# A change to a kernel

A Trainium2 kernel in Tile. Each change is traced through the code before it is run; then its result is given, and at the end why.

## The inputs

From the reference program:

~~~python
D_MODEL = 1024
BATCH = 1
SEQ = 256
DEPTH = 2
HEAD_DIM = 64
A_HEADS = 8
A_KV_HEADS = 2
A_GROUP = A_HEADS // A_KV_HEADS
A_WINDOW = 128
A_BLOCK = 128
A_BAND_BLOCKS = 3
B_HEADS = 8
GRID_W = 64
B_MAX_ROWS = 8
B_WIN_C = 16
B_QBLOCK_C = 16
B_KBAND_C = 32
FFN_HIDDEN = -(-8 * D_MODEL // (3 * 256)) * 256
ROPE_THETA = 10000.0
EPS = 1e-6
NEG = -1e30
A_Q_W = A_HEADS * HEAD_DIM
A_KV_W = A_KV_HEADS * HEAD_DIM
B_W = B_HEADS * HEAD_DIM
IN_WIDTHS = [A_Q_W, A_KV_W, A_KV_W, B_W, B_W, B_W, D_MODEL, D_MODEL]
IN_COLS = sum(IN_WIDTHS)
IN_SPLITS = np.cumsum(IN_WIDTHS)[:-1].tolist()
N_HEADS_A = 8
HEAD_DIM_A = 64
D_A = N_HEADS_A * HEAD_DIM_A
ATTN_PATTERNS = ((128, 1), (512, 4), (2048, 16))
ATTN_BLOCK = 128
NUM_BUCKETS = 32
MAX_DISTANCE = 2048
N_HEADS_M = 4
HEAD_DIM_M = 128
D_M = N_HEADS_M * HEAD_DIM_M
CONV_K = 4
MLSTM_CHUNK = 128
P_IN = 3 * D_A + 2 * D_M
D_FF = 2816
N_EXPERTS = 8
TOP_K = 2
D_FF_E = 3584
N_DENSE = (DEPTH + 1) // 2
N_MOE = DEPTH // 2
def setup_inputs(seed=0):
    out = dict(first_inputs(seed))
    for name, value in second_inputs(seed + 1).items():
        if name != "x":
            out[name + "_2"] = value
    return out
def setup_inputs(seed=0):
    import zlib
    import numpy as np
    out = dict(_drawn_inputs(seed))
    spreads = {}
    factors = {'attn_norm_g': 7.415,
     'q_norm_a': 8.0,
     'k_norm_a': 8.0,
     'sink_a': 8.0,
     'q_norm_b': 8.0,
     'k_norm_b': 8.0,
     'rel_bias_b': 2.836,
     'rel_bias_2': 3.507,
     'b_gate_2': 8.0,
     'conv_b_2': 8.0,
     'm_norm_g_2': 25.453,
     'router_b_2': 8.0}
    for name, (base, spread) in spreads.items():
        noise = np.random.default_rng([zlib.crc32(name.encode()), seed]).standard_normal(out[name].shape)
        drawn = base * np.exp(spread * noise) if base else spread * noise
        out[name] = __import__('jax').numpy.asarray(drawn.astype(out[name].dtype))
    for name, factor in factors.items():
        out[name] = (out[name] * factor).astype(out[name].dtype)
    return out
~~~

## The kernel

This version passes the check below. Parts that the changes do not touch are left out, as marked.

~~~python
import contextlib
import math
import numpy as np
import concourse.bass as bass
import concourse.tile as tile
from concourse import mybir
# ... lines 7 to 12 stand in the diff
S, D, NL, FF, FE, NE = 256, 1024, 2, 2816, 3584, 8
NEG = -1e30
ALPHA = (2.0 * NL) ** 0.25
TWO_PI = 2.0 * math.pi
MAGIC = 12582912.0
_BUFS = {
    "raw": 4, "wh": 5, "wl": 5, "s2": 24, "bc": 2, "tiny": 40, "mm": 4, "ax": 4,
# ... lines 20 to 26 stand in the diff
_BESIDE = 1
_POOL = 2
_EVERY = 10
_EXTRA = ["0", "1", "2", "s2"]
_LEAD = 4
_GROUPS = 1
_COLS = {}
def _constants():
    p = np.arange(128)
    cols = {}
    cols["ident"] = np.eye(128)
    cols["inv"] = np.tile((10000.0 ** (-np.arange(32, dtype=np.float64) / 32))[None, :], (128, 1))
    key = np.arange(S)[None, :]
    far = np.where(np.abs(key[:, :128] + 128 - p[:, None]) <= 128, 0.0, NEG)
    cols["mask"] = np.concatenate([far.T, np.zeros((128, 128)), far], axis=1)
    low = p[None, :] <= p[:, None]
    cols["cmask"] = np.where(low, 0.0, NEG)
    cols["cmaskT"] = np.where(low.T, 0.0, NEG)
    cols["upper"] = (p[:, None] <= p[None, :]).astype(float)
    cols["supper"] = (p[:, None] < p[None, :]).astype(float)
    cols["ones"] = np.ones((128, 128))
    cols["iota"] = np.tile(p[None, :] + 1.0, (128, 1))
    cols["fold"] = (p[:, None] % 8 == np.arange(8)[None, :]).astype(float)
    cols["rev8"] = np.tile((8.0 - np.arange(8))[None, :], (128, 1))
    at = 0
# ... lines 52 to 80 left out
class Weights:
    def __init__(self):
        self.pieces, self.parts = [], []
        self.size = {}
    def add(self, blocks, w, e):
        name = "wpre" if e is None else "wexp"
        per, sub = 2048 // w, 1024 // w
        for i in range(0, len(blocks), per):
            part = blocks[i : i + per]
            n = len(part)
            key = (name, e)
            at = self.size.get(key, 0)
            self.size[key] = at + 128 * n * w
            for j in range(0, n, sub):
                self.parts.append((len(self.pieces), j, min(sub, n - j)))
            self.pieces.append((name, e, at, n, w, part))
class Stream:
    def __init__(self, k, order, e=None):
        self.k, self.order, self.e = k, order, e
        self.used = self.split = self.loaded = self.over = 0
        self.raw, self.ready = {}, {}
        self.to_pool = 0
        self.done, self.held, self.lead = -1, True, _AHEAD
        self.slots, last, used = [], {}, {}
        ring, many = ["raw"] * _BUFS["raw"], {"raw": _BUFS["raw"], "s2": _GROUPS}
        wide = e is None
        for i, piece in enumerate(order.pieces):
            if wide and piece[0] == "wexp":
                ring, wide = _EXTRA + ring + ["bc"], False
            if i == len(order.pieces) - 12:
                ring = [a for a in ring if a != "bc"]
            a = ring.pop(0)
            ring.append(a)
            used[a] = used.get(a, -1) + 1
            slot = a, used[a] % many.get(a, 1)
            self.slots.append((a, last.get(slot, -1)))
            last[slot] = i
    def room(self, a, n, w):
        k = self.k
        if a == "raw":
            return [k.tl(k.ring, "raw", [128, n, w])], n
        if a == "bc":
            return [k.row(1024).rearrange("p (n w) -> p n w", w=w) for _ in range(2)], 1024 // w
        if a == "s2":
            return [k.s2(1, 512) for _ in range(n)], 1
        at = 2048 * int(a)
        return [k.wide[:, at : at + n * w].rearrange("p (n w) -> p n w", w=w)], n
    def load(self, upto):
        k = self.k
        while self.loaded < len(self.order.pieces) and (self.loaded < upto or self.slots[self.loaded][1] <= self.done):
            if self.held and self.slots[self.loaded][0] == "bc":
                return
            name, e, at, n, w, _ = self.order.pieces[self.loaded]
            size = 128 * n * w
            a = self.slots[self.loaded][0]
            if name == "wpre":
                src = k.io[name][at : at + size].rearrange("(p n c) -> p n c", p=128, n=n)
            else:
                e = self.e if e < 0 else e
                src = k.io[name][bass.ds(e, 1), at : at + size].rearrange("o (p n c) -> (o p) n c", p=128, n=n)
            tiles, per = self.room(a, n, w)
            for i, raw in enumerate(tiles):
                k.nc.sync.dma_start(raw, src[:, per * i : per * i + per])
            self.raw[self.loaded] = tiles, per
            self.loaded += 1
    def ahead(self, upto):
        k = self.k
        nc = k.nc
        parts = self.order.parts
        while self.split < min(upto, len(parts)):
            p, j, m = parts[self.split]
            e = self.order.pieces[p][1]
            self.load(p + 1)
            (tiles, per), w = self.raw[p], self.order.pieces[p][4]
            wh = k.tl(k.ring, "wh", [128, m, w], F32R)
            wl = k.tl(k.ring, "wl", [128, m, w], F32R)
# ... lines 157 to 159 left out
            for i in range(0, m, step):
                h, l = wh[:, i : i + step], wl[:, i : i + step]
                raw = tiles[(j + i) // per][:, (j + i) % per : (j + i) % per + step]
                nc.scalar.copy(h, raw)
                engine.tensor_tensor(l, raw, h.bitcast(F32), op=ALU.subtract)
            self.ready[self.split] = [(wh[:, i], wl[:, i]) for i in range(m)]
            self.split += 1
            if self.split == len(parts) or parts[self.split][0] != p:
# ... lines 168 to 177 left out
class Transposed:
    def __init__(self, k, make):
        self.k, self.make = k, make
        self.tiles = None
        self.gens, self.r, self.rh = {}, [None, None], [None, None]
    def parts(self):
        if self.tiles is None:
            k = self.k
            self.tiles = [k.tl(k.keep, tag, [128, 8, S], F32R) for tag in ("xTh", "xTl")]
        return self.tiles
    def feed(self, t, n):
        self.gens[t, n] = None
        self.gens[t, n] = self.k.go(self.make(t, n, self))
    def cut(self, t, n, src):
        hi, lo = (a[:, 4 * n : 4 * n + 4, 128 * t : 128 * t + 128] for a in self.parts())
        self.k.split_T(lambda i: src[:, 128 * i : 128 * i + 128], 4, hi, lo)
    def all(self):
        self.k.finish(*self.gens.values())
    def __call__(self, t, k):
        self.k.finish(self.gens[t, k // 4])
        hi, lo = self.parts()
        return hi[:, k, 128 * t : 128 * t + 128], lo[:, k, 128 * t : 128 * t + 128]
class Kernel:
    def __init__(self, tc, io, upto="all", orders=None):
        self.tc, self.nc, self.io = tc, tc.nc, io
# ... lines 203 to 205 left out
        self.order = self.orders[0]
        self.stream = None if self.dry else Stream(self, self.order)
        self.uid = 0
        self.ev = 0
        self.side = []
    def tl(self, pool, tag, shape, dt=F32):
        self.uid += 1
        if self.dry:
            return _Nothing()
        return pool.tile(list(shape), dt, tag=tag, name=f"{tag}_{self.uid}", bufs=_BUFS.get(tag, 1))
    def s2(self, *shape, dt=F32):
        return self.tl(self.work, "s2", [128, *shape], dt)
    def row(self, *shape):
        return self.tl(self.work, "bc", [128, *shape])
    def tiny(self, *shape):
        return self.tl(self.small, "tiny", [128, *shape])
    def ax(self, *shape):
        return self.tl(self.psum, "ax", [128, *shape])
    def mm(self, *shape):
        return self.tl(self.psum, "mm", [128, *shape])
    def c(self, name):
        a, b = _COLS[name]
        return self.cst[:, a:b]
    def bcast_row(self, dst, src, queue=None):
        (queue or self.nc.gpsimd).dma_start(dst, src.partition_broadcast(128))
    def go(self, gen):
        self.side.append(gen)
        self.step(gen)
        return gen
    def step(self, gen):
        try:
            next(gen)
        except StopIteration:
            self.side.remove(gen)
    def tick(self):
        for g in list(self.side):
            if g in self.side:
                self.step(g)
    def wait(self, name):
        for _ in range(_WAIT[name]):
            yield
    def until(self, *gens):
        while any(g in self.side for g in gens):
            yield
    def finish(self, *gens):
        for g in gens:
            while g in self.side:
                self.tick()
    def begin(self, blocks, w=512, e=None):
        if self.dry:
            self.order.add(blocks, w, e)
    def parts(self, n, w=512):
        sub = 1024 // w
        for j in range(0, n, sub):
            m = min(sub, n - j)
            yield j, ([(_Nothing(), _Nothing())] * m if self.dry else self.stream.next())
# ... lines 262 to 264 left out
    def mac(self, out, x, w, first, last):
        nc = self.nc
        (xh, xl), (wh, wl) = x, w
        nc.tensor.matmul(out, xh, wh, start=first, stop=False)
        nc.tensor.matmul(out, xh, wl, start=False, stop=False)
        nc.tensor.matmul(out, xl, wh, start=False, stop=last)
    def project(self, lhs, nk, cols, done, k0=0, w=512, outer=0):
# ... lines 272 to 274 left out
        def part(t, j, blocks):
            if out[t] is None:
                out[t] = self.mm(w)
            for i, b in enumerate(blocks):
# ... lines 279 to 285 left out
        gen = self.parts(nk, w)
        for _ in range(inner):
            j, blocks = next(gen)
# ... lines 289 to 291 left out
        rest = list(gen)
# ... lines 293 to 297 left out
    def project_T(self, xT, arr, l, c0, done):
        nc = self.nc
        self.begin([(128 * k, [(arr, (l,), c0, 512)]) for k in range(8)])
        out = [self.mm(2, S) for _ in range(2)]
        xT.all()
        hi, lo = xT.parts()
        for j, blocks in self.parts(8):
            for c in range(4):
                o = out[c // 2][:, c % 2]
                z = slice(128 * c, 128 * c + 128)
                for i, (wh, wl) in enumerate(blocks):
                    k = j + i
                    kw = dict(skip_group_check=True)
# ... lines 311 to 318 left out
    def evac(self, dst, src):
        nc = self.nc
        self.ev += 1
        if self.ev % 2:
            nc.scalar.copy(dst, src)
        else:
            nc.vector.tensor_copy(dst, src)
    def rstd(self, ss, shape, scale, eps):
        nc = self.nc
        r = self.tiny(*shape)
# ... lines 329 to 332 left out
    def split_T(self, src, n, hi, lo, scale=None):
        nc = self.nc
        ps = self.ax(n, 128)
        for i in range(n):
            nc.tensor.transpose(ps[:, i], src(i), self.c("ident"))
        if scale is None:
            nc.scalar.copy(hi, ps)
            nc.vector.tensor_tensor(lo, ps, hi.bitcast(F32), op=ALU.subtract)
        else:
            nc.scalar.activation(hi, ps, AF.Copy, scale=scale)
            nc.vector.scalar_tensor_tensor(lo, ps, scale, hi.bitcast(F32), op0=ALU.mult, op1=ALU.subtract)
    def to_T(self, src, n, dst):
        nc = self.nc
        ps = self.ax(n, 128)
        for i in range(n):
            nc.tensor.transpose(ps[:, i], src(i), self.c("ident"))
        self.evac(dst, ps)
    def plain(self, t, n, xT):
        z = slice(512 * n, 512 * n + 512)
        yield
        xT.cut(t, n, self.x[t][:, z])
    def scaled(self, g):
        ss = [self.tiny(2) for _ in range(2)]
        def f(t, n, xT):
            nc = self.nc
# ... lines 358 to 364 stand in the diff
                r = self.tl(self.small, "rms", [128, 2])
                nc.gpsimd.tensor_tensor(s[:, 0:1], s[:, 0:1], s[:, 1:2], op=ALU.add)
                nc.gpsimd.tensor_scalar(s[:, 0:1], s[:, 0:1], 1.0 / D, 1e-6, op0=ALU.mult, op1=ALU.add)
                nc.gpsimd.tensor_tensor(r[:, 0:1], s[:, 0:1], self.mhalf, op=ALU.pow)
                nc.gpsimd.tensor_scalar(r[:, 1:2], r[:, 0:1], 0.5, None, op0=ALU.mult)
                xT.r[t], xT.rh[t] = r[:, 0:1], r[:, 1:2]
            yield from self.wait("x")
            xT.cut(t, n, xg)
        return f
    def normed(self, g, b, routed=False):
        st = [self.tiny(2, 6) for _ in range(2)]
        def f(t, n, xT):
# ... lines 377 to 379 left out
            V.bn_stats(st[t][:, n], x[:, 512 * n : 512 * n + 512])
# ... lines 381 to 384 left out
            mv = self.tiny(2)
            V.bn_aggr(mv, st[t])
            r = self.rstd(mv[:, 1:2], (1,), 1.0, 1e-5)
            if t == 0 and not self.dry:
                self.stream.to_pool = _POOL
            Z = [slice(512 * i, 512 * i + 512) for i in range(2)]
            for z in Z:
                V.scalar_tensor_tensor(x[:, z], x[:, z], mv[:, 0:1], g[:, z], op0=ALU.subtract, op1=ALU.mult)
            for z in Z:
                V.scalar_tensor_tensor(x[:, z], x[:, z], r, b[:, z], op0=ALU.mult, op1=ALU.add)
            for i in range(2):
# ... lines 396 to 405 stand in the diff
            yield
    def rope_tables(self):
        nc = self.nc
        pos = self.tiny(2)
        V = nc.gpsimd
        V.tensor_copy(pos, self.pos)
        ang, n, nh, nl, t0 = [self.s2(2, 32) for _ in range(5)]
        def less(a, v):
            V.tensor_scalar(t0, a, v, None, op0=ALU.mult)
            V.tensor_tensor(ang, ang, t0, op=ALU.subtract)
# ... lines 416 to 418 left out
        V.tensor_scalar(n, n, MAGIC, None, op0=ALU.subtract)
        V.tensor_scalar(nh, n, 1.0 / 4096, MAGIC, op0=ALU.mult, op1=ALU.add)
        V.tensor_scalar(nh, nh, MAGIC, 4096.0, op0=ALU.subtract, op1=ALU.mult)
        V.tensor_tensor(nl, n, nh, op=ALU.subtract)
        rest, parts = TWO_PI, []
        for _ in range(4):
            m, e = math.frexp(rest)
            v = math.ldexp(round(math.ldexp(m, 11)), e - 11)
            parts.append(v)
            rest -= v
        for v in parts[:3]:
            for part in (nh, nl):
                less(part, v)
        less(n, parts[3])
        V.tensor_scalar(n, ang, 1.0 / TWO_PI, MAGIC, op0=ALU.mult, op1=ALU.add)
        V.tensor_scalar(n, n, MAGIC, None, op0=ALU.subtract)
        for v in parts:
            less(n, v)
        for _ in range(5):
            yield
        nc.vector.tensor_scalar(ang, ang, 3.1415925, -3.1415925, op0=ALU.min, op1=ALU.max)
        cos = self.tl(self.small, "cos", [128, 2, 32])
        sin = self.tl(self.small, "sin", [128, 2, 32])
        nsin = self.tl(self.small, "nsin", [128, 2, 32])
# ... lines 443 to 449 left out
    def rope_gains(self, g, scale):
        V = self.nc.vector
        gc = self.tl(self.small, "ropeg", [128, 2, 64])
        gs = self.tl(self.small, "ropeg", [128, 2, 64])
        for half in range(2):
            a = slice(32 * half, 32 * half + 32)
            b = slice(32 - 32 * half, 64 - 32 * half)
# ... lines 457 to 461 left out
    def head_norm(self, ps, nh, scale):
# ... lines 463 to 465 left out
        ss = self.tiny(nh)
# ... lines 467 to 476 left out
        V = self.nc.vector
# ... lines 478 to 486 left out
        V.tensor_tensor(out, qn, sw, op=ALU.add)
    def softmax_pair(self, t, h0, q, k, v, bias, nk, sink, o):
        nc = self.nc
        V = nc.vector
        nt = nk // 128
        ps = self.ax(2, nk)
# ... lines 493 to 496 left out
        yield from self.wait("s0")
        mx, nm, den = self.tiny(2), self.tiny(2), self.tiny(2)
# ... lines 499 to 506 left out
        yield from self.wait("s1")
        for i in range(2):
            nc.scalar.activation(P[:, i], P[:, i], AF.Exp, bias=nm[:, i : i + 1], accum_out=den[:, i : i + 1])
        if sink is not None:
            es = self.tiny(2)
            V.tensor_tensor(es, sink[:, h0 : h0 + 3 : 2], mx, op=ALU.subtract)
# ... lines 513 to 515 left out
        yield from self.wait("s2")
        pt = ps.rearrange("p a (b c) -> p (a b) c", c=128)
        PT = P.rearrange("p a (b c) -> p (a b) c", c=128)
        for i in range(2 * nt):
            nc.tensor.transpose(pt[:, i], PT[:, i], self.c("ident"))
        self.evac(PT, pt)
        yield from self.wait("s3")
# ... lines 523 to 527 left out
    def attention(self, deps, q, k, v, bias, nk, sink, y, beside=None):
        yield from self.until(*deps())
        yield from self.wait("a")
        jobs = [(t, h0) for t in range(2) for h0 in (0, 1, 4, 5)]
        live = []
        o, left = {}, {0: 4, 1: 4}
        while jobs or live:
            for item in list(live):
                t, gen = item
                try:
                    next(gen)
                except StopIteration:
                    live.remove(item)
                    left[t] -= 1
                    if left[t] == 0:
                        self.go(self.heads_out(o[t], y, t))
            if jobs and len(live) < (_BESIDE if beside in self.side else _PAIRS):
# ... lines 545 to 547 left out
                gen = self.softmax_pair(t, h0, q, k, v, bias, nk(t), sink, o[t])
# ... lines 549 to 553 left out
    def heads_out(self, o, y, t):
        y[t] = None
        yield from self.wait("o")
# ... lines 557 to 560 left out
    def ffn(self, xT, gate_up, down, first, nxt):
# ... lines 562 to 567 left out
        for seg in (6, 5):
            uT = {}
            def hidden(j, t, ps):
# ... lines 571 to 577 left out
                yield from self.wait("u")
# ... lines 579 to 592 left out
            last = done + seg == nj
# ... lines 594 to 604 left out
    def branches(self, G, which, l):
        V = self.nc.vector
        for br, (wait, y, arr, side) in enumerate(which):
            def lhs(t, k):
                self.finish(wait)
# ... lines 610 to 619 left out
    def mix(self, G, t, n):
        yield from self.wait("mix")
# ... lines 622 to 632 left out
    def first_block(self, l, xT, nxt, heads):
        nc = self.nc
        V = nc.vector
        io = self.io
# ... lines 637 to 644 left out
        G = [self.tl(self.keep, f"gate{t}", [128, 2 * D]) for t in range(2)]
# ... lines 646 to 650 left out
        def prep_q(t, ps):
# ... lines 652 to 659 left out
            yield from self.wait("q")
# ... lines 661 to 664 left out
        def prep_k(t, ps):
# ... lines 666 to 671 left out
            yield from self.wait("k")
# ... lines 673 to 679 left out
        self.project(xT, 8, W(1792, 512), keep_v, outer=4)
        self.project(xT, 8, W(0, 512), later(prep_q))
        self.project(xT, 8, W(512, 256), later(prep_k), w=256)
# ... lines 683 to 692 left out
        def prep_b(dst, gain):
            def f(t, ps):
                qn = yield from self.head_norm(ps, 8, xT.r[t])
                V.tensor_tensor(qn, qn, gain[:, None].to_broadcast([128, 8, 64]), op=ALU.mult)
                yield from self.wait("b")
# ... lines 698 to 719 left out
        xT = Transposed(self, self.scaled(g))
# ... lines 721 to 729 left out
        V = nc.vector
        e, z, q, p = [self.tiny(*shape) for _ in range(4)]
        V.tensor_scalar(e, f, -1.0, None, op0=ALU.mult)
        V.tensor_tensor(e, e, f, op=ALU.min)
        nc.scalar.activation(e, e, AF.Exp)
        yield
        V.tensor_scalar(z, e, 2.0, None, op0=ALU.add)
        V.reciprocal(z, z)
        V.tensor_tensor(z, z, e, op=ALU.mult)
        V.tensor_tensor(q, z, z, op=ALU.mult)
# ... lines 740 to 745 left out
        V.tensor_tensor(p, p, z, op=ALU.mult)
        V.tensor_scalar(e, f, 0.0, None, op0=ALU.min)
        V.tensor_tensor(e, e, p, op=ALU.subtract)
        yield
        return e
    def conv(self, ps, taps, h, xx, wait):
        nc = self.nc
        V = nc.vector
# ... lines 754 to 761 left out
        V.scalar_tensor_tensor(a, th, 1.0, a, op0=ALU.add, op1=ALU.mult)
        xx[h] = d
    def mlstm(self, l, deps, xx, thz, mg, bif, wif, out):
        nc = self.nc
        V, T = nc.vector, nc.tensor
        sc = 128.0 ** -0.5
        wm = []
        for i in range(3):
            w = self.s2(4, 128)
            nc.gpsimd.dma_start(w, self.io["w_m"][l, :, 4 * i : 4 * i + 4])
            wm.append(w)
        yield from self.until(*deps)
        yield from self.wait("m0")
        xms, xcs = [xx[h][:, 0] for h in range(4)], [xx[h][:, 1] for h in range(4)]
        qk, vT = [], []
        for h in range(4):
            ps = self.ax(2, S)
            T.matmul(ps[:, 0], wm[0][:, h], xcs[h], start=True, stop=True)
            T.matmul(ps[:, 1], wm[1][:, h], xcs[h], start=True, stop=True)
            d = self.s2(2, S)
            nc.scalar.activation(d, ps, AF.Copy, scale=0.5)
            qk.append(d)
            yield from self.wait("m1")
        for h0 in range(0, 4, 2):
            ps, d = self.ax(2, S), self.s2(2, S)
            for h in range(2):
                T.matmul(ps[:, h], wm[2][:, h0 + h], xms[h0 + h], start=True, stop=True)
            nc.scalar.copy(d, ps)
            vT += [d[:, 0], d[:, 1]]
            yield from self.wait("m2")
        psg = self.ax(2, 8)
        for t in range(2):
            z = slice(128 * t, 128 * t + 128)
            for i in range(12):
                src = (qk[i % 4][:, 0], qk[i % 4][:, 1], vT[i % 4])[i // 4]
                T.matmul(psg[:, t], src[:, z], wif[:, i], start=i == 0, stop=i == 11)
        gi, gf = self.tiny(2, 4), self.tiny(2, 4)
        V.tensor_tensor(gi, psg[:, :, 0:4], bif[:, None, 0:4].to_broadcast([128, 2, 4]), op=ALU.add)
        V.tensor_tensor(gf, psg[:, :, 4:8], bif[:, None, 4:8].to_broadcast([128, 2, 4]), op=ALU.add)
        yield from self.wait("m3")
        vv = self.wide[:, 3072:5136].rearrange("p (n h d) -> p n h d", n=4, h=4)
        vx = []
        for t in range(2):
            ps = self.ax(4, 128)
            for h in range(4):
                T.matmul(ps[:, h], xms[h][:, 128 * t : 128 + 128 * t], wm[2][:, h], start=True, stop=True)
            d = vv[:, t]
            nc.gpsimd.memset(d[:, :, 128:129], 1.0)
            nc.scalar.copy(d[:, :, 0:128], ps)
            vx.append(d)
            yield from self.wait("m4")
        ps = self.ax(4, 128)
        for h in range(4):
            T.matmul(ps[:, h], xcs[h][:, 0:128], wm[1][:, h], start=True, stop=True)
        kt = self.s2(4, 128)
        nc.scalar.activation(kt, ps, AF.Copy, scale=0.5 * sc)
        lf = yield from self.log_sigmoid(gf, (2, 4))
        ps = self.ax(3, 4)
        for t in range(2):
            T.matmul(ps[:, t], self.c("upper"), lf[:, t], start=True, stop=True)
        T.matmul(ps[:, 2], self.c("ones"), lf[:, 0], start=True, stop=True)
        b, r, mp = self.tiny(3, 4), self.tiny(2, 4), self.tiny(2, 4)
        V.tensor_copy(b, ps)
        V.tensor_tensor(r, gi, b[:, 0:2], op=ALU.subtract)
        nc.gpsimd.memset(mp[:, 0], 0.0)
        yield from self.wait("m5")
        C = None
        for t in range(2):
            z = slice(128 * t, 128 * t + 128)
            mx = self.tiny(4)
            A, W = self.s2(4, 128), self.s2(4, 128)
            ps = self.ax(4, 128)
            for h in range(4):
                T.transpose(ps[:, h], r[:, t, h : h + 1].to_broadcast([128, 128]), self.c("ident"))
# ... lines 836 to 840 left out
            yield from self.wait("m6")
            pss = self.ax(4, 128)
            for h in range(4):
                T.matmul(pss[:, h], qk[h][:, 1, z], qk[h][:, 0, z], start=True, stop=True)
            yield from self.wait("m7")
            for h in range(4):
                T.transpose(ps[:, h], mx[:, h : h + 1].to_broadcast([128, 128]), self.c("ident"))
            V.tensor_tensor(A, self.c("cmaskT")[:, None].to_broadcast([128, 4, 128]), ps, op=ALU.subtract)
# ... lines 849 to 852 left out
            em = self.tiny(4)
            V.tensor_tensor(em, b[:, t], mx, op=ALU.add)
            nc.scalar.activation(em, em, AF.Exp, scale=-1.0)
            if t:
                iw = self.tiny(4)
                V.tensor_tensor(iw, mp[:, 1], mx, op=ALU.subtract)
                nc.scalar.activation(iw, iw, AF.Exp)
            yield from self.wait("m8")
            V.scalar_tensor_tensor(W, pss, sc, A, op0=ALU.mult, op1=ALU.mult)
            yield from self.wait("m9")
            num = vv[:, 2]
            for h0 in range(0, 4, 2):
                ps = self.ax(2, 129)
                for h in range(2):
                    T.matmul(ps[:, h], W[:, h0 + h], vx[t][:, h0 + h], start=True, stop=True)
                nc.scalar.copy(num[:, h0 : h0 + 2], ps)
            yield from self.wait("m10")
            if t == 0:
                V.tensor_tensor(kt, kt, A[:, :, 127:128].to_broadcast([128, 4, 128]), op=ALU.mult)
                yield from self.wait("m11")
                C = vv[:, 3]
                for h0 in range(0, 4, 2):
                    ps = self.ax(2, 129)
                    for h in range(2):
                        T.matmul(ps[:, h], kt[:, h0 + h], vx[0][:, h0 + h], start=True, stop=True)
                    nc.scalar.copy(C[:, h0 : h0 + 2], ps)
            else:
                for h0 in range(0, 4, 2):
                    ps = self.ax(2, 129)
                    for h in range(2):
                        T.matmul(ps[:, h], qk[h0 + h][:, 0, z], C[:, h0 + h], start=True, stop=True)
                    for h in range(2):
                        V.scalar_tensor_tensor(num[:, h0 + h], ps[:, h], iw[:, h0 + h : h0 + h + 1], num[:, h0 + h], op0=ALU.mult, op1=ALU.add)
                    yield from self.wait("m12")
            den = self.tiny(4)
# ... lines 888 to 892 left out
            mv, st = self.tiny(4, 2), self.tl(self.small, "stats", [128, 4, 6])
            V.tensor_tensor(y, num[:, :, 0:128], den[:, :, None].to_broadcast([128, 4, 128]), op=ALU.mult)
            for h in range(4):
                V.bn_stats(st[:, h], y[:, h])
                V.bn_aggr(mv[:, h], st[:, h])
            rs = self.rstd(mv[:, :, 1], (4,), 1.0, 1e-5)
            yield from self.wait("m13")
            for h in range(4):
                V.tensor_scalar(y[:, h], y[:, h], mv[:, h, 0:1], rs[:, h : h + 1], op0=ALU.subtract, op1=ALU.mult)
            f = y.rearrange("p h d -> p (h d)")
            V.tensor_tensor(f, f, mg, op=ALU.mult)
            V.scalar_tensor_tensor(f, thz[t], 1.0, f, op0=ALU.add, op1=ALU.mult)
            yield from self.wait("m14")
            hi, lo = self.s2(4, 128, dt=F32R), self.s2(4, 128, dt=F32R)
            self.split_T(lambda i: y[:, i], 4, hi, lo, scale=0.5)
            out[t] = hi, lo
    def ln_rows(self, l, i):
        g, b = self.row(D), self.row(D)
# ... lines 911 to 916 stand in the diff
        x = self.x
        taps = self.tl(self.small, "taps", [128, 4, 5])
        nc.gpsimd.dma_start(taps, io["taps"][l])
        wif = self.tl(self.small, "wif", [128, 12, 8])
        nc.gpsimd.dma_start(wif, io["w_if"][l])
        bif = self.tl(self.small, "bif", [128, 8])
        self.bcast_row(bif, io["b_if"][l])
        mg = self.wide[:, 5136:5648]
        self.bcast_row(mg, io["m_g"][l])
        if l == 0:
            self.bias2 = self.wide[:, 0:3072].rearrange("p (a b) -> p a b", a=8)
            nc.gpsimd.dma_start(self.bias2, io["bias_d"])
            lc = self.s2(384)
            nc.gpsimd.dma_start(lc, io["lc"])
            nc.gpsimd.tensor_tensor(self.bias2, self.bias2, lc[:, None].to_broadcast([128, 8, 384]), op=ALU.add)
        bias = self.bias2
        G = [self.tl(self.keep, f"gate{t}", [128, 2 * D]) for t in range(2)]
        xx, thz, convs = {}, {}, []
        def conv(c, ps):
            for i in range(2):
                convs.append(self.go(self.conv(ps[:, i], taps[:, c + i], c + i, xx, None)))
# ... lines 938 to 943 left out
        M = self.go(self.mlstm(l, convs, xx, thz, mg, bif, wif, ym))
        qT, kT, va = {}, {}, {}
        def keep(dst, scale):
            def f(c, ps):
                d = self.s2(2, S)
                nc.scalar.activation(d, ps, AF.Copy, scale=scale)
                dst[c // 2] = d
            return f
        def keep_v(t, ps):
            va[t] = self.s2(512)
            self.evac(va[t], ps)
        self.project_T(xT, "w_in_2", l, 0, keep(qT, 0.125))
        self.project_T(xT, "w_in_2", l, 512, keep(kT, 1.0))
        self.project(xT, 8, [("w_in_2", (l,), 1024, 512)], keep_v)
        half = lambda h: slice(64 * (h % 2), 64 * (h % 2) + 64)
        pair = lambda h: (h // 4, h // 2 % 2)
        A = self.go(self.attention(
# ... lines 961 to 966 left out
        for n in range(2):
            bg = self.row(D)
            self.bcast_row(bg, io["b_gate"][l, n])
            for j in range(2):
                def gate(t, ps):
                    g = G[t][:, D * n + 512 * j : D * n + 512 * j + 512]
                    V.tensor_tensor(g, ps, bg[:, 512 * j : 512 * j + 512], op=ALU.add)
                    nc.scalar.activation(g, g, AF.Tanh, scale=0.5)
                self.project(xT, 8, [("w_gate_2", (l,), D * n + 512 * j, 512)], gate)
# ... lines 976 to 979 left out
        g, b = self.ln_rows(l, 0)
        xT = Transposed(self, self.normed(g, b, l % 2 == 1))
# ... lines 982 to 987 left out
        if l % 2 == 0:
            g, b = self.ln_rows(l, 1)
            nxt = Transposed(self, self.normed(g, b))
            self.ffn(xT, (("ffn_w13_2", (l // 2,), 0), ("ffn_w13_2", (l // 2,), FF)), ("ffn_w2_2", (l // 2,)), ALPHA, nxt)
            return nxt
        if self.upto == "pre":
            xT.all()
# ... lines 995 to 1019 stand in the diff
        rw = self.s2(8, 8)
        nc.gpsimd.dma_start(rw, io["router_w"])
        rs = self.tl(self.small, "r_w", [128, 8, 16], F32R)
        nc.scalar.copy(rs[:, :, 0:8], rw)
        V.tensor_tensor(rs[:, :, 8:16], rw, rs[:, :, 0:8].bitcast(F32), op=ALU.subtract)
# ... lines 1025 to 1049 stand in the diff
        bc = [128, 2, 8]
        rev = self.c("rev8")[:, None].to_broadcast(bc)
        def top(L):
            v, at, oh = self.tiny(2), self.tiny(2), self.tiny(2, 8)
            V.reduce_max(v, L, axis=AX.X)
            V.tensor_tensor(oh, L, v[:, :, None].to_broadcast(bc), op=ALU.is_equal)
            V.tensor_tensor(oh, oh, rev, op=ALU.mult)
# ... lines 1057 to 1073 stand in the diff
        def rest():
            for _ in range(8):
                yield
            e, w = self.tiny(2), self.tiny(2)
            V.tensor_tensor(e, v2, v1, op=ALU.subtract)
            nc.scalar.activation(e, e, AF.Exp)
            V.tensor_scalar(w, e, 1.0, None, op0=ALU.add)
            V.reciprocal(w, w)
            V.tensor_tensor(e, e, w, op=ALU.mult)
            V.tensor_tensor(o1, o1, w[:, :, None].to_broadcast(bc), op=ALU.mult)
# ... lines 1084 to 1091 stand in the diff
        for t in range(2):
            nc.gpsimd.tensor_scalar(self.x[t], self.x[t], ALPHA, None, op0=ALU.mult)
        return rest()
    def gather(self, key, side, got):
        nc = self.nc
        V, T = nc.vector, nc.tensor
        oh = self.s2(4, 128, dt=F32R)
        for t in range(2):
            V.tensor_scalar(oh[:, t], self.c("iota"), key[:, t], None, op0=ALU.is_equal)
        yield
        rows = []
        for n in range(2):
            ps = self.ax(512)
            z = slice(512 * n, 512 * n + 512)
            i = 0
            for t in range(2):
                for src in (self.xh, self.xl):
                    T.matmul(ps, oh[:, t], src[:, t, z], start=i == 0, stop=i == 3)
                    i += 1
# ... lines 1111 to 1127 stand in the diff
        self.finish(gen)
        oh, xh, xl = (_Nothing(),) * 3 if self.dry else parts
        hT, gens = {}, {}
        def hidden(j, ps):
            u = self.s2(2, 256)
            nc.scalar.activation(u[:, 0], ps[:, 0:256], AF.Silu)
            V.tensor_tensor(u[:, 1], ps[:, 256:512], u[:, 0], op=ALU.mult)
            yield from self.wait("h")
# ... lines 1136 to 1138 left out
        def scatter(n, ps):
            yh, yl = self.s2(512, dt=F32R), self.s2(512, dt=F32R)
            nc.scalar.copy(yh, ps)
            V.tensor_tensor(yl, ps, yh.bitcast(F32), op=ALU.subtract)
            yield from self.wait("y")
            for t in range(2):
                ps = self.ax(512)
                T.matmul(ps, oh[:, 2 + t], yh, start=True, stop=False)
# ... lines 1147 to 1152 stand in the diff
        for j in range(nj):
            if j == nj - 3:
                nxt = between()
            self.begin([(128 * k, [("exp_w13_2", (0,), 256 * j, 256), ("exp_w13_2", (0,), FE + 256 * j, 256)]) for k in range(8)], e=e)
            ps = self.mm(512)
            for k0, blocks in self.parts(8):
                for i, b in enumerate(blocks):
                    k = k0 + i
                    self.mac(ps, (xh[:, k], xl[:, k]), b, k == 0, k == 7)
                if k == 7:
                    gens[j] = self.go(hidden(j, ps))
# ... lines 1164 to 1166 left out
        for n in range(2):
            self.begin([(128 * k, [("exp_w2_2", (0,), 512 * n, 512)]) for k in range(nk)], e=e)
            ps = self.mm(512)
            for k0, blocks in self.parts(nk):
                for i, b in enumerate(blocks):
                    k = k0 + i
                    self.finish(gens[k // 2])
                    d = hT[k // 2]
                    self.mac(ps, (d[:, k % 2], d[:, 2 + k % 2]), b, k == 0, k == nk - 1)
                if k == nk - 1:
                    last = self.go(scatter(n, ps))
                self.tick()
                self.used()
        return nxt, last
    def moe(self, xT, l):
        nc, tc = self.nc, self.tc
        V = nc.vector
        xT.all()
        rest = self.route()
        col = lambda a, e: a[:, :, e : e + 1]
        def gather(e):
            got = []
            return self.go(self.gather(col(self.key, e), e % 2, got)), got
        got = gather(0)
        self.go(rest)
        if not self.dry:
            self.stream.held, self.stream.lead = False, _BUFS["wh"]
# ... lines 1194 to 1216 stand in the diff
        self.order = self.orders[1]
        self.stream = None if self.dry else Stream(self, self.order, e)
        yield
        self.order, self.stream = before
    def run(self):
        nc, tc, io = self.nc, self.tc, self.io
        with tc.tile_pool(name="keep", bufs=1) as self.keep, tc.tile_pool(name="ring", bufs=1) as self.ring, \
             tc.tile_pool(name="work", bufs=1) as self.work, tc.tile_pool(name="small", bufs=1) as self.small, \
             tc.tile_pool(name="psum", bufs=4, space=bass.MemoryType.PSUM) as self.psum, tc.manual_schedule():
            self.pos = self.tl(self.small, "posi", [128, 2], I32)
            nc.gpsimd.dma_start(self.pos, io["pos"])
            heads = self.heads_g(0)
            self.x = [self.tl(self.keep, f"x{t}", [128, D]) for t in range(2)]
            self.wide = self.tl(self.work, "wide", [128, 6144])
            self.cst = self.tl(self.keep, "cst", [128, _CST.shape[1]])
            g = self.row(D)
            nc.sync.dma_start(self.x[0], io["x"][0:128])
            nc.sync.dma_start(self.cst[:, 0:160], io["cst"][:, 0:160])
            self.bcast_row(g, io["attn_g"][0], nc.sync)
            nc.sync.dma_start(self.x[1], io["x"][128:256])
            if not self.dry:
                self.stream.load(2)
            nc.sync.dma_start(self.cst[:, 160:], io["cst"][:, 160:])
            if not self.dry:
                self.stream.load(_BUFS["raw"])
            self.mhalf = self.tl(self.small, "mhalf", [128, 1])
# ... lines 1243 to 1248 left out
            self.tables = self.go(self.rope_tables())
            for l in range(NL):
                if l:
                    heads = self.heads_g(l)
                if l + 1 < NL:
                    g = self.row(D)
                    self.bcast_row(g, io["attn_g"][l + 1])
# ... lines 1256 to 1260 left out
                if self.upto == f"a{l}":
                    xT.all()
                    for t in range(2):
                        nc.sync.dma_start(io["out"][128 * t : 128 * t + 128], self.x[t])
# ... lines 1265 to 1267 left out
            self.finish(*self.side)
def _bias_b(rb):
# ... lines 1270 to 1277 left out
    n = rb.shape[2] * rb.shape[3]
    at = np.where(valid, dr * rb.shape[3] + np.clip(dc, 0, 30), n)
    flat = np.concatenate([rb.reshape(2, 8, n), np.full((2, 8, 1), NEG, np.float32)], axis=2)
    got = flat[:, :, at]
    return np.ascontiguousarray(got.transpose(0, 2, 1, 3, 4)).reshape(2, 128, 8 * 6 * 64)
def _bias_d(rb):
# ... lines 1284 to 1288 left out
    return rb[bucket].transpose(0, 2, 1)
def _small(inp):
    a = {}
    a["x"] = inp["x"].reshape(S, D)
    a["pos"] = inp["positions"].reshape(2, 128).T
# ... lines 1294 to 1306 left out
    a["b_gate"] = inp["b_gate_2"].reshape(2, 2, D)
    a["ln_g"], a["ln_b"] = inp["ln_g_2"], inp["ln_b_2"]
# ... lines 1309 to 1313 left out
def _pack(out, order, inp, name, e):
    for n, at_e, at, nb, w, part in order.pieces:
        if (n, at_e) != (name, e):
            continue
        rows = []
        for k0, cols in part:
            rows.append(np.concatenate([inp[r[0]][r[1]][k0 : k0 + 128, r[2] : r[2] + r[3]] for r in cols], axis=1))
        block = np.concatenate(rows, axis=1)
        out[at : at + block.size] = block.reshape(-1)
def build(inp, upto="all"):
# ... lines 1324 to 1326 left out
    io = {k: nc.dram_tensor(f"in_{k}", v.shape, mybir.dt.from_np(v.dtype), kind="ExternalInput").ap() for k, v in arrays.items()}
    sizes = {"wpre": (sum(int(np.prod(inp[k].shape)) for k in _PRE),), "wexp": (NE, 3 * D * FE)}
    for k, shape in sizes.items():
        io[k] = nc.dram_tensor(f"in_{k}", shape, F32, kind="ExternalInput").ap()
    io["out"] = nc.dram_tensor("out_0_dram", (S, D), F32, kind="ExternalOutput").ap()
    dry = Kernel(_Nothing(), {k: _Nothing() for k in io}, upto)
    dry.run()
    with tile.TileContext(nc) as tc:
        Kernel(tc, io, upto, dry.orders).run()
# ... lines 1336 to 1338 left out
    for e in range(NE):
        _pack(arrays["wexp"][e], dry.orders[0], {n: inp[n][:, e] for n in ("exp_w13_2", "exp_w2_2")}, "wexp", 0)
    return nc, {f"in_{k}": v for k, v in arrays.items()}
def kernel(**inputs):
# ... lines 1343 to 1345 left out
    return r.results[0]["out_0_dram"].reshape(1, S, D)
~~~

## The check

Each version is built for the chip and then run in the instruction-level simulator with its race detector on. The run must end, and the outputs must be finite and agree with the reference within bounds. A version can fail by a data race, a semaphore race, a deadlock, NaN or inf, wrong values, a read of memory that it has not written, or a refusal by the build. The simulator fills memory that was never written with NaN and refuses most reads of bytes that still belong to an earlier tile. Tile gives a tile its slot at its first write; tiles of one tag take their slots in the order in which the code first writes them, while other ready work may be reordered; a deadlock over slots is found when the kernel is built.

## Change 1, to the kernel above

~~~diff
--- before.py
+++ after.py
@@ -7,6 +7,7 @@
 F32 = mybir.dt.float32
 F32R = mybir.dt.float32r
 I32 = mybir.dt.int32
+BF16 = mybir.dt.bfloat16
 AF = mybir.ActivationFunctionType
 ALU = mybir.AluOpType
 AX = mybir.AxisListType
@@ -20,7 +21,7 @@
     "gqb": 2, "hg": 2, "ropeg": 4, "taps": 2, "wif": 2, "bif": 2, "stats": 2, "rms": 4,
 }
 _AHEAD = 3
-_WAIT = {"g": 2, "h": 3, "y": 2, "a": 0, "q": 4, "k": 3, "b": 2, "s0": 1, "s1": 1, "s2": 2, "s3": 2, "o": 1, "mix": 3, "u": 3, "x": 2, "n0": 2, "n1": 1}
+_WAIT = {"r": 6, "g": 2, "h": 3, "y": 2, "a": 0, "q": 4, "k": 3, "b": 2, "s0": 1, "s1": 1, "s2": 2, "s3": 2, "o": 1, "mix": 3, "u": 3, "x": 2, "n0": 2, "n1": 1}
 _WAIT.update({f"m{i}": 1 for i in range(15)})
 _WAIT.update({"q": 5, "s3": 3, "n0": 3, "m0": 0, "m2": 2})
 _PAIRS = 3
@@ -107,7 +108,7 @@
         for i, piece in enumerate(order.pieces):
             if wide and piece[0] == "wexp":
                 ring, wide = _EXTRA + ring + ["bc"], False
-            if i == len(order.pieces) - 12:
+            if i == len(order.pieces) - 20:
                 ring = [a for a in ring if a != "bc"]
             a = ring.pop(0)
             ring.append(a)
@@ -358,7 +359,7 @@
             z = slice(512 * n, 512 * n + 512)
             xg = self.s2(512)
             nc.vector.tensor_tensor(xg, self.x[t][:, z], g[:, z], op=ALU.mult)
-            junk = self.wide[:, 5648:5904].bitcast(mybir.dt.bfloat16)
+            junk = self.wide[:, 5648:5904].bitcast(BF16)
             nc.scalar.activation(junk, self.x[t][:, z], AF.Square, accum_out=ss[t][:, n : n + 1])
             if n:
                 s = ss[t]
@@ -396,10 +397,9 @@
                 yield from self.wait("n1" if i else "n0")
                 xT.cut(t, i, x[:, Z[i]])
             if routed:
-                self.routed(t, xT)
+                self.split_x(t)
                 if t:
-                    for t in range(2):
-                        self.split_x(t)
+                    self.routed(xT)
         return f
     def until_set(self, d, key):
         while key not in d:
@@ -911,6 +911,21 @@
         self.bcast_row(g, self.io["ln_g"][l, i])
         self.bcast_row(b, self.io["ln_b"][l, i])
         return g, b
+    def last_rows(self, l):
+        nc = self.nc
+        rows = []
+        for src in (self.io["ln_g"][l, 1], self.io["ln_b"][l, 1]):
+            for n in range(2):
+                r = self.s2(512)[0:1]
+                nc.gpsimd.dma_start(r, src[512 * n : 512 * n + 512].rearrange("(o c) -> o c", o=1))
+                rows.append(r)
+        yield from self.wait("r")
+        self.rows = [self.row(D) for _ in range(2)]
+        for i in range(4):
+            ps = self.ax(512)
+            nc.tensor.matmul(ps, self.c("ones")[0:1], rows[i], start=True, stop=True)
+            self.evac(self.rows[i // 2][:, 512 * (i % 2) : 512 * (i % 2) + 512], ps)
+            yield
     def second_block(self, l, xT):
         nc, io = self.nc, self.io
         V = nc.vector
@@ -995,25 +1010,23 @@
             for t in range(2):
                 nc.sync.dma_start(io["out"][128 * t : 128 * t + 128], x[t])
             return
-        self.last_norm(*self.moe(xT, l))
-    def last_norm(self, g, b):
+        self.moe(xT, l)
+    def last_norm(self, st, g, b):
         nc = self.nc
         V = nc.vector
-        st, mv, r, m = [], [], [], []
+        mv, r = [], []
         for t in range(2):
-            st.append(self.tiny(2, 6))
             mv.append(self.tiny(2))
-            for n in range(2):
-                V.bn_stats(st[t][:, n], self.x[t][:, 512 * n : 512 * n + 512])
             V.bn_aggr(mv[t], st[t])
             r.append(self.rstd(mv[t][:, 1:2], (1,), 1.0, 1e-5))
+        Z = [slice(512 * n, 512 * n + 512) for n in range(2)]
         for t in range(2):
-            for n in range(2):
-                z = slice(512 * n, 512 * n + 512)
-                x = self.x[t][:, z]
-                V.scalar_tensor_tensor(x, x, mv[t][:, 0:1], g[:, z], op0=ALU.subtract, op1=ALU.mult)
-                V.scalar_tensor_tensor(x, x, r[t], b[:, z], op0=ALU.mult, op1=ALU.add)
-            nc.sync.dma_start(self.io["out"][128 * t : 128 * t + 128], self.x[t])
+            x = self.x[t]
+            for z in Z:
+                V.scalar_tensor_tensor(x[:, z], x[:, z], mv[t][:, 0:1], g[:, z], op0=ALU.subtract, op1=ALU.mult)
+            for z in Z:
+                V.scalar_tensor_tensor(x[:, z], x[:, z], r[t], b[:, z], op0=ALU.mult, op1=ALU.add)
+                nc.sync.dma_start(self.io["out"][128 * t : 128 * t + 128, z], x[:, z])
     def load_router(self):
         nc, io = self.nc, self.io
         V = nc.vector
@@ -1025,25 +1038,30 @@
         rb = self.tl(self.small, "r_b", [16, 1])
         nc.gpsimd.dma_start(rb, io["router_b"])
         self.router = rs, rb
-        self.logits = self.ax(2, 8)
-    def routed(self, t, xT):
+        self.counts = self.tl(self.small, "r_c", [128, 256], BF16)
+        nc.gpsimd.tensor_copy(self.counts[:, 0:128], self.c("supper"))
+        nc.gpsimd.tensor_copy(self.counts[:, 128:256], self.c("ones"))
+    def routed(self, xT):
         nc = self.nc
         T = nc.tensor
         rs, rb = self.router
-        ps = self.ax(128)
-        for k in range(8):
-            for i, a in enumerate(xT.parts()):
-                T.matmul(ps[0:16], rs[:, k], a[:, k, 128 * t : 128 * t + 128], start=k == i == 0, stop=k == 7 and i == 1)
-        both = self.s2(128)[0:16]
-        nc.vector.tensor_scalar(both, ps[0:16], rb, None, op0=ALU.add)
-        T.matmul(self.logits[:, t], both, self.c("fold")[0:16], start=t == 0, stop=True, skip_group_check=True)
+        ps = self.ax(2, 128)[0:16]
+        for i, a in enumerate(xT.parts()):
+            for t in range(2):
+                for k in range(8):
+                    T.matmul(ps[:, t], rs[:, k], a[:, k, 128 * t : 128 * t + 128], start=i == t == k == 0, stop=i == 1 and k == 7, skip_group_check=True)
+        both = self.s2(2, 128)[0:16]
+        nc.vector.tensor_scalar(both, ps, rb, None, op0=ALU.add)
+        self.logits = self.ax(2, 8)
+        for t in range(2):
+            T.matmul(self.logits[:, t], both[:, t], self.c("fold")[0:16], start=t == 0, stop=True, skip_group_check=True)
+    def split_x(self, t):
+        nc = self.nc
         if t == 0:
             self.xh = self.tl(self.keep, "gate0", [128, 2, D], F32R)
             self.xl = self.tl(self.keep, "gate1", [128, 2, D], F32R)
-    def split_x(self, t):
-        nc = self.nc
         nc.scalar.copy(self.xh[:, t], self.x[t])
-        nc.vector.tensor_tensor(self.xl[:, t], self.x[t], self.xh[:, t].bitcast(F32), op=ALU.subtract)
+        nc.gpsimd.tensor_tensor(self.xl[:, t], self.x[t], self.xh[:, t].bitcast(F32), op=ALU.subtract)
     def route(self):
         nc = self.nc
         V, T = nc.vector, nc.tensor
@@ -1057,17 +1075,18 @@
             V.reduce_max(at, oh, axis=AX.X)
             V.tensor_tensor(oh, oh, at[:, :, None].to_broadcast(bc), op=ALU.is_equal)
             return v, oh
-        keep = lambda n: self.tl(self.small, n, [128, 2, 8])
-        gate, sel, key = keep("r_gate"), keep("r_sel"), keep("r_key")
+        keep = lambda n, dt=F32: self.tl(self.small, n, [128, 2, 8], dt)
+        gate, sel, key = keep("r_gate"), keep("r_sel", BF16), keep("r_key")
         L = self.tiny(2, 8)
         v1, o1 = top(self.logits)
         V.scalar_tensor_tensor(L, o1, -3e38, self.logits, op0=ALU.mult, op1=ALU.add)
         v2, o2 = top(L)
         V.tensor_tensor(sel, o1, o2, op=ALU.add)
         ps = self.ax(3, 8)
-        T.matmul(ps[:, 0], self.c("supper"), sel[:, 0], start=True, stop=True)
-        T.matmul(ps[:, 1], self.c("ones"), sel[:, 0], start=True, stop=False)
-        T.matmul(ps[:, 1], self.c("supper"), sel[:, 1], start=False, stop=True)
+        before, ones = self.counts[:, 0:128], self.counts[:, 128:256]
+        T.matmul(ps[:, 0], before, sel[:, 0], start=True, stop=True)
+        T.matmul(ps[:, 1], ones, sel[:, 0], start=True, stop=False)
+        T.matmul(ps[:, 1], before, sel[:, 1], start=False, stop=True)
         V.scalar_tensor_tensor(key, ps[:, 0:2], 1.0, sel, op0=ALU.add, op1=ALU.mult)
         self.gate, self.key = gate, key
         self.most = self.tl(self.small, "r_most", [128, 1], I32)
@@ -1084,8 +1103,8 @@
             V.tensor_tensor(o2, o2, e[:, :, None].to_broadcast(bc), op=ALU.mult)
             V.tensor_tensor(gate, o1, o2, op=ALU.add)
             ps = self.ax(8)
-            T.matmul(ps, self.c("ones"), sel[:, 0], start=True, stop=False)
-            T.matmul(ps, self.c("ones"), sel[:, 1], start=False, stop=True)
+            T.matmul(ps, ones, sel[:, 0], start=True, stop=False)
+            T.matmul(ps, ones, sel[:, 1], start=False, stop=True)
             most = self.tiny(1)
             V.reduce_max(most, ps, axis=AX.X)
             V.tensor_copy(self.most, most)
@@ -1111,17 +1130,17 @@
             rows.append(self.s2(512))
             self.evac(rows[n], ps)
             yield
-        ps = self.ax(2, 128)
-        for t in range(2):
-            T.transpose(ps[:, t], oh[:, t].bitcast(F32), self.c("ident"))
-        nc.scalar.copy(oh[:, 2:4], ps)
         both = self.tl(self.keep, ("xTh", "xTl")[side], [128, 2, 8, 128], F32R)
         for n in range(2):
             yield from self.wait("g")
             z = slice(4 * n, 4 * n + 4)
             self.split_T(lambda i: rows[n][:, 128 * i : 128 * i + 128], 4, both[:, 0, z], both[:, 1, z])
+        ps = self.ax(2, 128)
+        for t in range(2):
+            T.transpose(ps[:, t], oh[:, t].bitcast(F32), self.c("ident"))
+        nc.scalar.copy(oh[:, 2:4], ps)
         got += [oh, both[:, 0], both[:, 1]]
-    def expert(self, e, got, gate, between):
+    def expert(self, e, got, gate, between, added):
         nc = self.nc
         V, T = nc.vector, nc.tensor
         gen, parts = got
@@ -1147,6 +1166,7 @@
                 T.matmul(ps, oh[:, 2 + t], yl, start=False, stop=True)
                 xs = self.x[t][:, 512 * n : 512 * n + 512]
                 V.scalar_tensor_tensor(xs, ps, gate[:, t], xs, op0=ALU.mult, op1=ALU.add)
+                added(t, n)
                 yield
         nj = FE // 256
         nxt = None
@@ -1194,23 +1214,31 @@
             self.stream.load(0)
             self.stream.ahead(self.stream.used + self.stream.lead)
             self.stream.lead = _LEAD
+        st = [self.tl(self.small, f"r_st{t}", [128, 2, 6]) for t in range(2)]
         for e in range(NE):
-            got, last = self.expert(e, got, col(self.gate, e), lambda: gather(e + 1) if e + 1 < NE else None)
-        rows = self.ln_rows(l, 1)
-        self.finish(last)
+            end = e + 1 == NE
+            got, last = self.expert(
+                e, got, col(self.gate, e),
+                lambda: self.go(self.last_rows(l)) if end else gather(e + 1),
+                lambda t, n: V.bn_stats(st[t][:, n], self.x[t][:, 512 * n : 512 * n + 512]) if end else None,
+            )
+        self.finish(*self.side)
         n = nc.values_load(self.most[0:1, 0:1], min_val=0, max_val=S)
         with tc.If(n > 128):
             V.tensor_scalar(self.key, self.key, -128.0, None, op0=ALU.add)
             with tc.For_i(0, NE) as e, self.again(e):
                 got = []
                 gen = self.go(self.gather(col(self.key, 0), 0, got))
-                _, last = self.expert(-1, (gen, got), col(self.gate, 0), lambda: None)
+                _, last = self.expert(-1, (gen, got), col(self.gate, 0), lambda: None, lambda t, n: None)
                 self.finish(last)
                 for a in (self.key, self.gate):
                     spare = self.tiny(2, 8)
                     V.tensor_copy(spare, a)
                     V.tensor_copy(a[:, :, 0:7], spare[:, :, 1:8])
-        return rows
+            for t in range(2):
+                for n in range(2):
+                    V.bn_stats(st[t][:, n], self.x[t][:, 512 * n : 512 * n + 512])
+        self.last_norm(st, *self.rows)
     @contextlib.contextmanager
     def again(self, e):
         before = self.order, self.stream
~~~

### Trace

1. The hunks, in order.
 - `BF16` is named, and `junk` uses the name.
 - `_WAIT["r"] = 6` is added.
 - The `bc` cut in `Stream` moves from the last 12 pieces to the last 20.
 - `normed` calls `split_x(t)` per half and `routed(xT)` once, at t=1.
 - `last_rows` is new: four `s2` tiles sliced `[0:1]`, two `bc` rows, four `ax` banks in turn.
 - `last_norm` takes `st` and stores `out` in 512-column halves.
 - `load_router` builds `counts` [128,256] bf16; `logits` moves into `routed`.
 - `routed` uses one `ax` bank for both halves; `split_x` allocates `gate0`/`gate1` and uses Pool.
 - `sel` becomes bf16, against bf16 `counts`.
 - `gather` transposes `oh` later.
 - `expert` gets `added`; `moe` gets `r_st0`/`r_st1`, new lambdas, a wider `finish`, and `bn_stats` inside the `If`.

2. Cut of 20: are both `bc` slots free when `self.rows` is written? At w=512 a piece has 2048/512 = 4 blocks, so each j takes 2 pieces. The down pass has nk = 28, so 7 pieces for each n and 14 in all. `between()` runs before j = 11, leaving j = 11, 12, 13 (6 pieces) plus 14, which is 20. Every `bc` piece therefore has an index below len-20 and was handed out by `stream.next()`, which requires its split to have been emitted. Later pieces cannot use `bc`. `orders[1]` starts with `wide` False, so its ring never contains `bc`, and the rows survive the `For_i`.

3. `last_rows` operands. Each `r` is [1,512], filled by `nc.gpsimd.dma_start` from 512 contiguous values of DRAM. The matmul has lhsT `ones[0:1]` = [1,128] and rhs [1,512], both fp32, giving [128,512], which is exactly one 2 KiB bank. K=1 reads only partition 0, the partition the DMA wrote; the other 127 stay unread. `evac` runs on ScalarE or VectorE, both of which may read PSUM. i = 0..3 writes rows 0, 0, 1, 1 at columns 0, 512, 0, 512, so all 2x1024 columns are filled before `last_norm`.

4. Can four more `s2` tiles exhaust the 24? The printed `room` takes 4 for a stream group, and `oh` takes 1. The wait of 6 plus four steps spans about ten ticks from j = 11; with parts of two blocks that reaches about the start of j = 13, if the omitted lines tick once per part. Live then: about 12 `hT`, one `u` and one new `hT`, 1 `oh`, 4 stream, and at most 4 rows, about 23, while the rows are already being released. The last expert has no next gather, so the 3 tiles that it would take (`oh` and two rows) are absent. No cycle appears in the printed lines; the tick lines are left out.

5. `split_x(0)` now writes `gate1` before t=1 is done. Could G[1] still be needed? `xl` shares tag `gate1` (bufs 1), and its first write moves from the end of t=1 to the end of t=0. If `mix` for t=1 were emitted later, the write would wait for a read behind it. After t=0's statistics, the generator still passes `wait("n0")` = 3 and `wait("n1")` = 1 before `split_x`. `mix` waits 3 for either half. The lines that order the two (inside `project`, `branches`, `mix`) are left out; nothing printed shows `mix` for t=1 emitted that late. This remains the least certain place.

6. `routed` at t=1: are t=0's columns of `xTh`/`xTl` written? The old code allocated `self.xh` at t=0 and used it at t=1, so t=0's tail precedes t=1's. Both cuts of t=1 come just before the call. All 256 columns are written, and `x[0]` is final when `split_x(0)` reads it. `route` scales `x` by ALPHA later; Tile orders that against the Pool and ScalarE reads.

7. PSUM flags in `routed`. The only start is at i=t=k=0, and it clears the bits of the whole bank in quadrant 0, as the Trainium skill's PSUM page states. At i=0, t=1, k=0 the bits of columns 128..255 are clear, so that matmul overwrites; the remaining 30 accumulate. Columns are disjoint, and no second start occurs. `logits[:,1]` likewise overwrites after the start at t=0. `ps` is [16,2,128], `rb` is [16,1], `both[:,t]` is [16,128] and `fold[0:16]` is [16,8]: the shapes agree. `logits` now occupies a bank for less time.

8. Does bf16 lose counts? `before`, `ones` and `sel` hold only 0 and 1, exact in bf16, and sums up to 256 accumulate in fp32 PSUM. Both matmul operands are bf16. `key` is fp32. `counts` is written by Pool from `cst`, SBUF to SBUF, before `route` reads it. `xl` on Pool also touches SBUF only, so the ban on Pool in PSUM is not met.

9. `gather`: the `oh` transposes read `oh[:,0:2]`, untouched meanwhile, and write `oh[:,2:4]` before `got +=`. `expert` runs `finish(gen)` first, so `scatter` sees them.

10. Late-bound `end`: could expert 6's trailing `scatter` see True? Yes, its `added` may then emit `bn_stats` into `st`. Expert 7's update of the same (t, n) comes later and rewrites all six values, so the final statistics are right; VectorE emits both and Tile tracks the overwrite. `gather(e + 1)` is called at once, so its `e` is current.

11. The tail. `finish(*self.side)` drains both scatters and `last_rows`, so `st` and `rows` are complete before the `If`. When it is taken, x changes in the loop and the four `bn_stats` are redone inside the `If`, after the loop. When it is not, the earlier statistics describe x. `last_norm` covers columns 0..511 and 512..1023 of both x tiles, each stored after its second operation.

12. Space: `counts` adds 512 bytes per partition and `r_st` two small tiles, while `sel` shrinks. Growth is below 1 KiB, and the total cannot be formed because part of `_BUFS` is left out.

13. Weighing: no certain fault was found. The riskiest new access is the early first write of `gate1` in `split_x(0)`, as far as the lines show; a failure there would be a deadlock. The `bc` reuse closes exactly at 20 pieces. The forecast is a pass.

Verdict before the run: it passes the check (chance of passing: 84 in 100).

### Result

The version passed the check.

## Why change 1 passed

A near version deadlocked:

~~~text
DeadlockException: Deadlock detected!
Tile bc_4447_20284 (needed by I-20288, InstTensorCopy from kernel.py::324) is waiting for a slot of tag 'bc' of pool 'work' (bufs=2); all of that tag's slots are held by bc_4399_20097, bc_4400_20098.
Tile raw_4457_20312 (needed by I-20313, InstDMACopy from kernel.py::144) is waiting for a slot of tag 'raw' of pool 'ring' (bufs=4); all of that tag's slots are held by raw_4385_20043, raw_4392_20071, raw_4439_20250, raw_4446_20276.
Tile ax_4463_20337 (needed by I-20338, InstMatmult from kernel.py::926) is waiting for a slot of tag 'ax' of pool 'psum' (bufs=4); all of that tag's slots are held by ax_4449_20286, ax_4451_20290, ax_4454_20305, ax_4459_20323.
[cut]
~~~

From that version to this one:

~~~diff
--- before.py
+++ after.py
@@ -109,5 +109,5 @@
             if wide and piece[0] == "wexp":
                 ring, wide = _EXTRA + ring + ["bc"], False
-            if i == len(order.pieces) - 12:
+            if i == len(order.pieces) - 20:
                 ring = [a for a in ring if a != "bc"]
             a = ring.pop(0)
~~~

The easiest break was the first write of `self.rows`, two `bc` tiles, while the weight stream still uses the two `bc` slots. `if i == len(order.pieces) - 20:` prevents it. `between()` runs at `j == nj - 3`, that is j = 11 of 14. What remains is 3 × 2 pieces for gate and up plus 2 × 7 for `exp_w2_2`, 20 in all. So every piece placed in `bc` comes no later than the last expert's j = 10, and its splits, the readers of the slots, are emitted before the row copies.

With 12, pieces of j = 11 to 13 and the first two down pieces could still sit in `bc`, and one such piece takes both slots. The message shows this: `bc_4447_20284`, needed by an InstTensorCopy (likely `evac` in `last_rows`), waits on `bc_4399_20097` and `bc_4400_20098`, likely one stream piece whose splits come after the copy. The stalled `raw` load and `ax` matmul are likely consequences. The rule, that a tile gets its slot at its first write and a tag's tiles take slots in code order, comes from the statement of the check; the message shows the full slots. The near version got no program, so nothing of it reaches a chip.

The trace in hindsight. Step 2 decided it: its count of 20 pieces is exactly the line that separates the two versions. One reason in it is false: step 12 says that part of `_BUFS` is left out, but the kernel prints its first line of entries and the first diff's context prints the rest up to the closing brace; what the left-out lines hide is some of the tiles and their shapes. The pass settles step 4's doubt over the 24 `s2` slots and step 5's over the earlier first write of `gate1`: neither deadlocks in this build. Both steps rested on left-out lines, step 4 on the tick placement and the `hT` tiles, step 5 on the order in which `project`, `branches` and `mix` are emitted. Step 13 named `gate1` as the riskiest access, though the near version failed at `bc`, which step 2 had already closed.

To carry over. When new tiles are written under a tag that a prefetch stream borrows, and the tag's slots cannot hold the stream's tiles and the new ones together, count the stream pieces still to come at the point of the new first write, and check that the stream gives that tag up at least that many pieces before its end.
